# A change to a kernel

A Trainium2 kernel in raw Bass. Each change is traced through the code before it is run; then its result is given, and at the end why.

## The inputs

From the reference program:

~~~python
D_MODEL = 1024
BATCH = 1
SEQ = 256
DEPTH = 2
D_FF = 2816
NORM_EPS = 1e-6
NSA_HEADS = 8
NSA_KV_HEADS = 2
NSA_GROUP = NSA_HEADS // NSA_KV_HEADS
NSA_HEAD_DIM = 64
CMP_BLOCK = 32
CMP_STRIDE = 16
SEL_BLOCK = 64
SEL_TOPK = 16
WINDOW = 512
Q_BLOCK = 128
ROPE_THETA = 10000.0
FORCE_SCORE = 1e4
SSD_HEADS = 16
SSD_HEAD_DIM = 64
SSD_D_INNER = SSD_HEADS * SSD_HEAD_DIM
SSD_GROUPS = 2
SSD_STATE = 128
SSD_CONV = 4
SSD_CHUNK = 128
SSD_NORM_EPS = 1e-5
RWKV_HEAD_DIM = 64
RWKV_HEADS = D_MODEL // RWKV_HEAD_DIM
DECAY_LORA = 64
AAA_LORA = 64
GATE_LORA = 160
RWKV_GN_EPS = 64e-5
N_EVEN = (DEPTH + 1) // 2
N_ODD = DEPTH // 2
NSA_Q_W = NSA_HEADS * NSA_HEAD_DIM
NSA_KV_W = NSA_KV_HEADS * NSA_HEAD_DIM
SSD_XBC = SSD_D_INNER + 2 * SSD_GROUPS * SSD_STATE
IN_SPLITS = (NSA_Q_W, NSA_KV_W, NSA_KV_W, NSA_KV_W, NSA_KV_W, NSA_KV_W, NSA_KV_W,
             NSA_HEADS * 3, SSD_D_INNER, SSD_XBC, SSD_HEADS)
IN_WIDTH = sum(IN_SPLITS)
MIX_OUT_WIDTH = NSA_Q_W + SSD_D_INNER
def setup_inputs(seed=0):
    out = dict(first_inputs(seed))
    for name, value in second_inputs(seed + 1).items():
        if name != "x":
            out[name + "_2"] = value
    return out
def setup_inputs(seed=0):
    import zlib
    import numpy as np
    out = dict(_drawn_inputs(seed))
    spreads = {}
    factors = {'a_cmp_pe_k': 64.0,
     'a_cmp_pe_v': 8.0,
     'c_w1': 8.0,
     'c_w2': 8.0,
     'c_ln_b': 4.487,
     'gdn_norm_w_2': 64.0,
     'moe_group_b_2': 25.653,
     'moe_expert_b_2': 30.569}
    for name, (base, spread) in spreads.items():
        noise = np.random.default_rng([zlib.crc32(name.encode()), seed]).standard_normal(out[name].shape)
        drawn = base * np.exp(spread * noise) if base else spread * noise
        out[name] = __import__('jax').numpy.asarray(drawn.astype(out[name].dtype))
    for name, factor in factors.items():
        out[name] = (out[name] * factor).astype(out[name].dtype)
    return out
~~~

## The kernel

This version passes the check below. Parts that the changes do not touch are left out, as marked.

~~~python
from contextlib import ExitStack
import numpy as np
import concourse.bass as bass
import concourse.mybir as mybir
from concourse.alu_op_type import AluOpType as ALU
F32 = mybir.dt.float32
F32R = mybir.dt.float32r
ACT = mybir.ActivationFunctionType
AX = mybir.AxisListType.X
P = 128
D = 1024
T = 256
C = D // P
# ... lines 14 to 19 left out
FB = 256
# ... lines 21 to 28 left out
        self.at, self.parts, self.n, self.first = {}, [], 0, 0
# ... lines 30 to 33 left out
        self.at[name] = (self.n, a.shape[1])
# ... lines 35 to 47 left out
def shape_constants(pk, gains):
# ... lines 49 to 65 left out
    inv = (10000.0 ** (-np.arange(0, 64, 2, dtype=np.float32) / np.float32(64))).astype(np.float32)
# ... lines 67 to 86 left out
def lay_out(a):
# ... lines 88 to 90 left out
    def by_columns(w):
        for n in range(0, w.shape[1], FB):
            slots.append(columns_slot(w[:, n:n + FB]))
# ... lines 94 to 101 left out
    for layer in range(2):
# ... lines 103 to 131 left out
            pk.features("d_skip", np.repeat(a["b_d_skip"][0], 64))
            pk.features("ssd_norm", a["b_norm_w"][0])
# ... lines 134 to 145 stand in the diff
            lora = np.zeros((P, 2, D), np.float32)
            lora[:, 0], lora[:32, 1] = a["c_g2"][0][:P], a["c_g2"][0][P:]
            slots.append(lora.reshape(P, SLOT))
            by_rows(a["c_w_o"][0])
            for n in ("w0", "a0", "k_k", "k_a", "r_k", "ln_g", "ln_b"):
# ... lines 151 to 187 left out
        self.engine, self.stage, self.real = None, "", False
# ... lines 189 to 210 left out
    def up(self, name, *key):
        if not self.real:
            assert self.engine_of.setdefault(name, self.engine) == self.engine, name
            self.used_in.setdefault(name, set()).add(self.stage)
            self.raised.append((name, key))
            return None, 1
        return self.sems[name], 1
    def ge(self, name, *key):
        if not self.real:
            return None, 0
        return self.sems[name], self.values[name, key]
# ... lines 222 to 237 left out
    def take(self, e, key, *used_up, of=(4, 5, 6, 7)):
        b = of[self.turn % len(of)]
        self.turn += 1
        for signal in self.until.get(b, ()):
            e.wait_ge(*self.k.ge(*signal))
        self.until[b] = used_up
        self.place[key] = b
        return self.k.bank[b]
    def at(self, *key):
        return self.k.bank[self.place.get(key, 0)]
class Weights:
# ... lines 249 to 265 left out
    def take(self):
        self.to_use += 1
        return self.to_use - 1
# ... lines 269 to 272 left out
    def done(self, i, *signals):
        loc, mem, _ = self.where[i]
        self.load(loc, mem, *signals)
class Kernel:
    def __init__(self, nc, x_in, w_in, pack_in, out, n_slots, at, first):
# ... lines 278 to 282 left out
        self.up, self.ge = self.signals.up, self.signals.ge
# ... lines 284 to 286 left out
        sb = lambda n, s, t=F32: c.enter_context(nc.sbuf_tensor(n, s, t))
        self.ring = sb("weight_ring", [P, RING, SLOT])
# ... lines 289 to 292 left out
        self.unused = sb("unused_result", [P, 1])
        self.y_sums, self.y_part, self.y_dev, self.y_inv = (sb(m, [P, n]) for m, n in (("y_square_sums", 4), ("out_part", 2), ("out_deviation", 2), ("out_inverse", 2)))
# ... lines 295 to 301 stand in the diff
        self.weights = Weights(self, n_slots)
        for i in range(RING):
            self.weights.load(i, self.ring[:, i, :])
        self.stages = []
    def par(self, name, lo=0, n=None, rows=P):
        o, w = self.params_at[name]
        return self.pk[0:rows, o + lo:o + (w if n is None else lo + n)]
# ... lines 309 to 359 left out
        run("PE", self.tensor_program)
# ... lines 361 to 373 left out
        on = {"PE": block.tensor, "DVE": block.vector, "ACT": block.scalar, "POOL": block.gpsimd, "SP": block.sync}
# ... lines 375 to 379 left out
def halves(ps, m=2):
    return ps[:, :].rearrange("p (m t) -> p m t", m=m)
def column_half(w, n):
# ... lines 383 to 385 left out
class Stage:
# ... lines 387 to 393 left out
    def sb(self, name, shape, dtype=F32, stack=None):
        return (stack or self.mem).enter_context(self.k.nc.sbuf_tensor(f"{name}_{self.n}", shape, dtype))
    def begun(self):
        return (self.k.stages[self.n - 1].y_key(3),) if self.n else ()
    def begin(self, e):
        for signal in self.begun():
            e.wait_ge(*self.k.ge(*signal))
        if self.n == 1:
            e.wait_ge(self.k.params_in, 16)
# ... lines 403 to 408 left out
    def early_act(self, e):
        self.begin(e)
    def early_dve(self, e):
        self.begin(e)
    def early_pool(self, e):
        self.begin(e)
# ... lines 415 to 423 left out
        ps = k.banks.take(e, (self.n, key), ("deviation", self.n, key))
# ... lines 425 to 465 left out
    def back_act(self, e, scale=1.0):
# ... lines 467 to 483 left out
    def back_dve(self, e, gain, scale=1.0):
# ... lines 485 to 509 left out
    def product_buffers(self, stack, chunks=C, depth=3):
        self.x_r = self.sb(f"source_hi_lo{len(self.units)}", [P, 2, chunks, T], F32R, stack)
        self.w_r = self.sb(f"weight_hi_lo{len(self.units)}", [P, depth, 2, D], F32R, stack)
        self.depth, self.unit0 = depth, len(self.units)
    def plan_units(self, n_slots, half, on_pool=0):
        k = self.k
        for _ in range(n_slots):
            i = k.weights.take()
            for n in range(2):
                u = len(self.units)
                self.units.append((i, half(k.weights.mem(i), n), self.w_r[:, (u - self.unit0) % self.depth], u - self.depth if u - self.depth >= self.unit0 else None))
                if u - self.unit0 < on_pool:
                    self.on_pool.add(u)
            k.weights.done(i, self.lo_key(u))
# ... lines 524 to 527 left out
    def split_act(self, e, u):
        k = self.k
        i, src, w, before = self.units[u]
        e.wait_ge(*k.weights.landed(i))
        if before is not None:
            e.wait_ge(*k.ge("unit", self.n, before))
        e.activation(self.shaped(w[:, 0, :], src), src, ACT.Copy).then_inc(*k.up("weights_hi", self.n, u))
    def split_lo(self, e, u):
        k = self.k
        i, src, w, before = self.units[u]
        e.wait_ge(*k.ge("weights_hi", self.n, u))
        e.tensor_tensor(self.shaped(w[:, 1, :], src), src, self.shaped(w[:, 0, :], src).bitcast(F32), ALU.subtract).then_inc(*k.up(*self.lo_key(u)))
    def split_dve(self, e, u):
        if u not in self.on_pool:
            self.split_lo(e, u)
    def split_pool(self, e, u):
        if u in self.on_pool:
            self.split_lo(e, u)
    def source_act(self, e, tag, src, signals, free=None, bias=None):
        k = self.k
        for c in range(len(signals)):
            if free is not None and c == 0:
                e.wait_ge(*k.ge(*free))
            if signals[c] is not None:
                e.wait_ge(*k.ge(*signals[c]))
            if bias is None:
                e.activation(self.x_r[:, 0, c, :], src[:, c, :], ACT.Copy).then_inc(*k.up("source_hi", self.n, tag, c))
            else:
                e.activation(self.x_r[:, 0, c, :], src[:, c, :], ACT.Identity, bias=bias[:, c:c + 1]).then_inc(*k.up("source_hi", self.n, tag, c))
    def source_lo(self, e, tag, src, c, bias=None):
        k = self.k
        e.wait_ge(*k.ge("source_hi", self.n, tag, c))
        if bias is None:
            e.tensor_tensor(self.x_r[:, 1, c, :], src[:, c, :], self.x_r[:, 0, c, :].bitcast(F32), ALU.subtract).then_inc(*k.up("source_lo", self.n, tag, c))
        else:
            e.scalar_tensor_tensor(out=self.x_r[:, 1, c, :], in0=src[:, c, :], scalar=bias[:, c:c + 1], in1=self.x_r[:, 0, c, :].bitcast(F32),
                                   op0=ALU.add, op1=ALU.subtract).then_inc(*k.up("source_lo", self.n, tag, c))
    def source_dve(self, e, tag, src, chunks=C):
        for c in range(chunks):
            self.source_lo(e, tag, src, c)
# ... lines 568 to 571 left out
    def columns_pe(self, e, u, ps, tag=None):
        k, w = self.k, self.units[u][2]
        e.wait_ge(*k.ge(*self.lo_key(u)))
        for c in range(C):
            if tag is not None:
                e.wait_ge(*k.ge("source_lo", self.n, tag, c))
            cut = slice(c * P, (c + 1) * P)
            mm = self.mm3(e, ps, (w[:, 0, cut], w[:, 1, cut]), (self.x_r[:, 0, c, :], self.x_r[:, 1, c, :]), c == 0, c == C - 1)
        mm.then_inc(*k.up("unit", self.n, u))
    def out_rows_pe(self, e, first, tag, chunks=C):
# ... lines 582 to 594 left out
class Ffn(Stage):
# ... lines 596 to 603 left out
        self.x_r = self.sb("x_hi_lo", [P, 2, C, T], F32R)
# ... lines 605 to 643 left out
    def split_gate_up_act(self, e, j):
        k, n = self.k, self.n
        for m in range(2):
            src, hi, lo = self.gate_up_parts(j, m)
# ... lines 648 to 651 left out
    def split_gate_up_lo(self, e, j):
        k, n = self.k, self.n
        for m in range(2):
            src, hi, lo = self.gate_up_parts(j, m)
            e.wait_ge(*k.ge("weights_hi", n, "gate_up", j, m))
            e.tensor_tensor(lo, src, hi.bitcast(F32), ALU.subtract).then_inc(*k.up(*self.lo_key("gate_up", j, m)))
    def split_down_act(self, e, b, fc):
        k, n = self.k, self.n
        src, hi, lo = self.down_parts(b, fc)
# ... lines 661 to 664 left out
    def split_down_lo(self, e, b, fc):
        k, n = self.k, self.n
        src, hi, lo = self.down_parts(b, fc)
        e.wait_ge(*k.ge("weights_hi", n, "down", b, fc))
        e.tensor_tensor(lo, src, hi.bitcast(F32), ALU.subtract).then_inc(*k.up(*self.lo_key("down", b, fc)))
    def split_act(self, e, split):
        (self.split_gate_up_act if len(split) == 1 else self.split_down_act)(e, *split)
    def split_dve(self, e, split):
        (self.split_gate_up_lo if len(split) == 1 else self.split_down_lo)(e, *split)
    def early_act(self, e):
        self.begin(e)
        self.split_gate_up_act(e, 0)
# ... lines 677 to 735 left out
    def early_pool(self, e):
        self.begin(e)
        self.split_gate_up_lo(e, 0)
# ... lines 739 to 769 left out
        ps = [self.gate_up_bank(e, 0, q) for q in range(TT)]
# ... lines 771 to 788 left out
        ps = k.banks.take(e, (n, "x_sums"), ("x_deviation", n), of=(7,))
# ... lines 790 to 796 left out
        ps = k.banks.take(e, (n, "hidden_T", b), ("hidden_lo", n, b), of=(7,))
# ... lines 798 to 835 left out
class Conv(Stage):
    TAPS = 3
    def setup(self):
        k, K = self.k, self.TAPS
# ... lines 840 to 856 left out
    def early_act(self, e):
        self.begin(e)
        self.split_act(e, 0)
# ... lines 860 to 884 left out
    def dve(self, e):
        k, n, K = self.k, self.n, self.TAPS
# ... lines 887 to 915 left out
    def early_pool(self, e):
        self.begin(e)
        self.split_pool(e, 0)
    def pool(self, e):
        k, n, K = self.k, self.n, self.TAPS
# ... lines 921 to 927 left out
class Moe(Stage):
# ... lines 929 to 932 left out
    def setup(self):
        k, sb = self.k, self.sb
# ... lines 935 to 948 left out
        inner = ExitStack()
# ... lines 950 to 987 left out
        ps = k.banks.take(e, (n, "logits_T"), ("logits_T", n), of=(0,))
# ... lines 989 to 998 left out
        ps = k.banks.take(e, (n, "logits"), ("logits_biased", n), of=(1,))
# ... lines 1000 to 1030 left out
    def router_dve(self, e):
# ... lines 1032 to 1038 left out
        best, psel, m1, m2, g1, g2, top = (s[:, :, j:j + 1] for j in range(7))
        g2 = s[:, :, 5:6]
        tmp, grp, tmp2, els, e1, e2, rest, both = (s[:, :, 8 * j:8 * j + 8] for j in range(1, 9))
        ps = k.banks.at(n, "logits")[:, 0:T].rearrange("p (q f) -> p q f", q=TT)
# ... lines 1043 to 1093 left out
        (i_g, w_g), (i_u, w_u), _ = self.shared_slots[u // 2]
        ps = k.banks.take(e, (n, "shared", u), ("shared_hidden", n, u, 0), of=(4 + u % 3,))
# ... lines 1096 to 1128 left out
        ps = k.banks.take(e, (n, "ranks"), ("over_capacity", n), of=(7,))
# ... lines 1130 to 1137 left out
        ps = k.banks.at(n, "ranks")
# ... lines 1139 to 1183 left out
        ps = k.banks.take(e, (n, "gather", g, m), ("packed_h", n, g, m))
# ... lines 1185 to 1202 left out
        ps = k.banks.take(e, (n, "packed", p), ("packed_hidden", n, p))
# ... lines 1204 to 1228 left out
        ps = k.banks.take(e, (n, "turned", p), ("turned", n, p), ("place_gates", n, p), ("scatter", n, p))
# ... lines 1230 to 1238 left out
        ps = k.banks.at(n, "turned", p)
# ... lines 1240 to 1254 left out
        ps = k.banks.take(e, (n, "down", p, m), ("expert_lo", n, p, m))
# ... lines 1256 to 1462 left out
class Inverse:
# ... lines 1464 to 1466 left out
    def at(self, buf, nt, tag, nt_signal, t_free, nl_free):
        self.buf, self.nt, self.tag, self.nt_signal, self.t_free, self.nl_free = buf, nt, tag, nt_signal, t_free, nl_free
        return self
# ... lines 1470 to 1492 left out
        ps = k.banks.take(e, self.key("xt", l), ("inv_new_tt", *self.key(l)))
# ... lines 1494 to 1516 left out
    def dve(self, e, s):
# ... lines 1518 to 1525 left out
        elif s % 2 == 0:
            l, last = (s + 1) // 2, (s + 1) // 2 == len(self.levels) - 1
            e.wait_ge(*k.ge("inv_products", *self.key(l)))
            if not last:
                if l > 1:
                    e.wait_ge(*k.ge("inv_new_t", *self.key(l - 1)))
                e.tensor_tensor(b["t"][:, :, :], b["t"][:, :, :], heads4(k.banks.at(*self.key("tx", l))), ALU.subtract).then_inc(*k.up("inv_new_t", *self.key(l)))
            if l > 1:
                e.wait_ge(*k.ge("inv_new_tt", *self.key(l - 1)))
            e.tensor_tensor(b["tt"][:, :, :], b["tt"][:, :, :], heads4(k.banks.at(*self.key("xt", l))), ALU.subtract).then_inc(*k.up("inv_new_tt", *self.key(l)))
# ... lines 1536 to 1548 left out
class Modulation:
# ... lines 1550 to 1559 left out
    def fill(self, e, engine, pieces):
        done = self.written.get(engine, 0)
        for p in range(done, min(done + pieces, 2 * self.SLOTS + 1)):
            if engine == "PE":
                self.piece_pe(e, p)
            elif engine == "ACT" and p < 2 * self.SLOTS:
                self.piece_act(e, p)
            elif engine == "DVE" and p in (self.SLOTS, 2 * self.SLOTS):
                self.layer_dve(e, p // self.SLOTS - 1)
        self.written[engine] = min(done + pieces, 2 * self.SLOTS + 1)
# ... lines 1570 to 1590 left out
    def piece_act(self, e, p):
# ... lines 1592 to 1595 left out
        e.activation(k.mod_rows[:, p % 2, :], k.bank[1 + p % 2][:, 0:FB], ACT.Copy).then_inc(*k.up("mod_row", p))
    def layer_dve(self, e, i):
        k, mod, g = self.k, self.k.mod[i], self.k.gain
        part = lambda m: mod[:, m * C:(m + 1) * C]
        e.wait_ge(*k.ge("mod_column", (i + 1) * self.SLOTS - 1))
        e.tensor_tensor(mod[:, :], k.bank[0][:, 0:6 * C], k.par(f"ada_b{i}"), ALU.add).then_inc(*k.up("mod_summed", i))
# ... lines 1602 to 1606 left out
class Rwkv(Stage):
    KAPPA = float(np.exp(-0.5))
    LEVELS = (1, 2, 4, 8, 16, 32)
    def setup(self):
        k, sb, w = self.k, self.sb, self.k.weights
        self.r, self.kk_, self.v, self.sg, self.a = (sb(m, [P, C, T]) for m in ("r", "k", "v", "decay", "a"))
        self.g_hid, self.pend = sb("gate_hidden", [P, 2, T]), sb("chunk_decay", [P, C, 4])
        self.units = []
# ... lines 1615 to 1630 stand in the diff
        inner.close()
# ... lines 1632 to 1637 stand in the diff
        self.W, self.Stmp = isb("W", [P, 4, P]), isb("state_sum", [P, 4, P])
        inner.close()
        self.inverses = [Inverse(self, self.LEVELS, par) for par in range(2)]
        i = w.take()
        self.gate_w = (i, w.mem(i))
        self.out0 = len(self.units)
        self.product_buffers(self.mem)
        self.x_r_out = self.x_r
# ... lines 1646 to 1666 stand in the diff
            ps = k.banks.take(e, (n, tag, m), (empty, n, tag, m))
# ... lines 1668 to 1677 stand in the diff
            e.wait_ge(*k.weights.landed(i))
# ... lines 1679 to 1686 stand in the diff
            if h == 0:
                e.wait_ge(*k.weights.landed(i))
# ... lines 1689 to 1703 stand in the diff
        self.mod.fill(e, "PE", 99)
        self.heads_pe(e, "mean", k.y, ("y", n, 3), "y_less_mean")
        self.heads_pe(e, "var", self.a, ("y_squares", n), "y_var")
# ... lines 1707 to 1713 left out
        e.wait_ge(*k.ge("mod_summed", 1))
        self.out_rows_pe(e, self.out0, "out")
# ... lines 1716 to 1760 stand in the diff
        self.mod.fill(e, "ACT", 99)
        d, sq = self.sg, self.a
        self.use_out_buffers()
        self.split_act(e, self.out0)
        self.split_act(e, self.out0 + 1)
        e.wait_ge(*k.ge("y_less_mean", n, "mean", 3))
        e.activation(al(sq), al(d), ACT.Square).then_inc(*k.up("y_squares", n))
        e.wait_ge(*k.ge("y_var", n, "var", 3))
        e.activation(al(sq), al(sq), ACT.Ln).then_inc(*k.up("y_log", n))
        e.wait_ge(*k.ge("y_log", n))
        e.activation(al(sq), al(sq), ACT.Exp, scale=-0.5).then_inc(*k.up("y_inverse", n))
        self.source_act(e, "out", d, [("gated", n, c) for c in range(C)])
# ... lines 1773 to 1834 stand in the diff
        self.mod.fill(e, "DVE", 99)
        d, sq, y = self.sg, self.a, k.y
        self.use_out_buffers()
        self.split_dve(e, self.out0)
        self.split_dve(e, self.out0 + 1)
        for m in range(4):
            two = slice(2 * m, 2 * m + 2)
            e.wait_ge(*k.ge("head_sums", n, "mean", m))
            e.scalar_tensor_tensor(out=d[:, two, :], in0=halves(k.banks.at(n, "mean", m)), scalar=-1.0 / 64, in1=y[:, two, :], op0=ALU.mult, op1=ALU.add).then_inc(*k.up("y_less_mean", n, "mean", m))
        for m in range(4):
            two = slice(2 * m, 2 * m + 2)
            e.wait_ge(*k.ge("head_sums", n, "var", m))
            e.tensor_scalar(sq[:, two, :], halves(k.banks.at(n, "var", m)), 1.0 / 64, 64e-5, ALU.mult, ALU.add).then_inc(*k.up("y_var", n, "var", m))
        e.wait_ge(*k.ge("y_inverse", n))
        e.tensor_tensor(al(d), al(d), al(sq), ALU.mult).then_inc(*k.up("y_normed", n))
# ... lines 1850 to 1854 left out
            e.tensor_tensor(d[:, c, :], d[:, c, :], k.banks.at(n, "gate", c)[:, 0:T], ALU.mult).then_inc(*k.up("gated", n, c))
        self.source_dve(e, "out", d)
# ... lines 1857 to 1874 stand in the diff
            for q in range(TT):
                self.block_pool(e, sg, q)
        for c in range(C):
            e.wait_ge(*k.ge("y_affine", n, c))
            e.tensor_tensor(self.sg[:, c, :], self.sg[:, c, :], k.h[:, c, :], ALU.add).then_inc(*k.up("bonus_added", n, c))
# ... lines 1880 to 1882 left out
    MASKED = (("nt", "t", "A", "before64", -1.0), ("nl", "x", "A", "before64", 1.0), ("rb", "t", "R", "upto64", 1.0), ("rk", "x", "R", "upto64", 1.0))
    def it(self, sg, q):
        return 2 * sg + q
# ... lines 1886 to 1888 left out
    def block_pe(self, e, sg, q):
# ... lines 1890 to 1892 left out
        A, R = self.sg, self.r
        if it == 0:
            e.wait_ge(*k.ge("B", n))
            e.wait_ge(*k.ge("R", n))
# ... lines 1897 to 1901 left out
        for par in range(2):
            bf = self.bufs[par]
            for dst, L, Rh, mask, sign in self.MASKED:
# ... lines 1905 to 1909 left out
                mm.then_inc(*k.up("masked_product", n, it, par, dst))
        for par in range(2):
# ... lines 1912 to 1918 left out
        inv = [self.begin_inverse(par, it) for par in range(2)]
# ... lines 1920 to 1923 left out
        for j in (2 * q, 2 * q + 1):
            self.mod.fill(e, "PE", 2)
            s_now = self.S[j % 2]
            if j:
                ps = k.banks.take(e, (n, "AS", it, j), ("W", n, it, j))
                e.wait_ge(*k.ge("state", n, sg, j))
# ... lines 1930 to 1932 left out
            for par in range(2):
# ... lines 1934 to 1938 left out
                e.wait_ge(*k.ge(*inv[par].done()))
# ... lines 1940 to 1951 left out
            if j % 2:
# ... lines 1953 to 1955 left out
                for m in range(4):
# ... lines 1957 to 1962 left out
                    for par in range(2):
                        f = slice(par * 64, par * 64 + 64)
                        e.matmul(o[f], self.U[:, m, f], self.bufs[par]["rb"][:, m, :], start=False, stop=False, skip_group_check=True)
                        mm = e.matmul(o[f], self.tok["V"][:, m, f], self.bufs[par]["rk"][:, m, :], start=False, stop=par == 1, skip_group_check=True)
                mm.then_inc(*k.up("y_product", n, it))
# ... lines 1968 to 1974 stand in the diff
        for par in range(2):
            f = slice(par * 64, par * 64 + 64)
            e.wait_ge(*k.ge("lak_v", n, it, par))
            e.activation(self.lv[:, :, f], heads4(k.banks.at(n, "lv", it, par))[:, :, f], ACT.Copy).then_inc(*k.up("LakV", n, it, par))
        inv = [self.begin_inverse(par, it) for par in range(2)]
        for s in range(inv[0].steps):
            self.mod.fill(e, "ACT", 1)
            for v in inv:
                v.act(e, s)
        for j in (2 * q, 2 * q + 1):
            self.mod.fill(e, "ACT", 2)
            rows = slice((j % 2) * 64, (j % 2) * 64 + 64)
            for par in range(2):
# ... lines 1988 to 1991 left out
                e.activation(self.U_half[j % 2][rows, :, o], heads4(k.banks.at(n, "U", it, j, par))[rows, :, o], ACT.Copy).then_inc(*k.up("U_half", n, it, j, par))
            if j % 2:
                e.wait_ge(*k.ge("y_product", n, it))
                e.activation(k.y[:, 4 * sg:4 * sg + 4, q * P:(q + 1) * P], heads4(k.banks.at(n, "y", it)), ACT.Copy).then_inc(*k.up("y", n, it))
    def block_dve(self, e, sg, q):
        k, n, it = self.k, self.n, self.it(sg, q)
        tq = slice(q * P, (q + 1) * P)
        if it == 0:
            e.wait_ge(*k.ge("B", n))
        else:
            e.wait_ge(*k.ge("y", n, it - 1))
        for par in range(2):
            bf = self.bufs[par]
            for name, src in (("t", self.a), ("x", self.kk_)):
                e.tensor_scalar(bf[name][:, :, :], src[:, 4 * sg:4 * sg + 4, tq], self.rows_of(par), None, ALU.mult).then_inc(*k.up("head_rows", n, it, par, name))
            for dst, L, Rh, mask, sign in self.MASKED:
                e.wait_ge(*k.ge("masked_product", n, it, par, dst))
                e.scalar_tensor_tensor(out=bf[dst][:, :, :], in0=heads4(k.banks.at(n, dst, it, par)), scalar=sign, in1=four(k.par(mask)),
                                       op0=ALU.mult, op1=ALU.mult).then_inc(*k.up("masked", n, it, par, dst))
        inv = [self.begin_inverse(par, it) for par in range(2)]
# ... lines 2012 to 2015 left out
        for j in (2 * q, 2 * q + 1):
# ... lines 2017 to 2022 left out
            if j < 3:
                e.wait_ge(*k.ge("state_products", n, it, j))
                e.tensor_tensor(self.Stmp[:, :, :], heads4(k.banks.at(n, "S", it, j)), four(k.par("half_ones")), ALU.mult).then_inc(*k.up("state_sum", n, it, j, 0))
                e.wait_ge(*k.ge("state_sum", n, it, j, 0))
                if j:
                    e.wait_ge(*k.ge("state", n, sg, j))
# ... lines 2029 to 2032 left out
                e.tensor_tensor(s_next[:, :, :], self.Stmp[:, :, :], self.pend[:, 4 * sg:4 * sg + 4, j:j + 1].to_broadcast([P, 4, P]),
                                ALU.mult).then_inc(*k.up("state", n, sg, j + 1))
    def block_pool(self, e, sg, q):
# ... lines 2036 to 2042 left out
        for i in range(2):
            cols = k.par("cols_half", P * i, P).unsqueeze(1).to_broadcast([P, 4, P])
            e.tensor_tensor(self.R_half[i][:, :, :], self.r[:, 4 * sg:4 * sg + 4, tq], cols, ALU.mult).then_inc(*k.up("R_half", n, it, i))
        inv = [self.begin_inverse(par, it) for par in range(2)]
# ... lines 2047 to 2055 left out
class NsaSsd(Stage):
    TAPS, N_CMP, HEADS, DEEP = 4, 15, 16, 4
    SCALE = 64.0 ** -0.5
    def setup(self):
        k, w, K = self.k, self.k.weights, self.TAPS
# ... lines 2061 to 2071 left out
        self.x_r_in = self.x_r
# ... lines 2073 to 2101 left out
        sb = self.sb
# ... lines 2103 to 2139 left out
        ps = k.banks.take(e, (n, "rotate", u), ("rope_sin", n, u))
        e.wait_ge(*k.ge("qkv", n, u))
        e.matmul(ps[:, 0:T], k.par("turn"), self.roped(u), start=True, stop=True).then_inc(*k.up("rotated", n, u))
    def inputs_act(self, e):
        k, n, K = self.k, self.n, self.TAPS
# ... lines 2145 to 2174 left out
    def inputs_dve(self, e):
        k, n, K = self.k, self.n, self.TAPS
# ... lines 2177 to 2411 left out
        ps = k.banks.take(e, (n, "cumsum"), ("decay_less", n))
# ... lines 2413 to 2422 left out
        ps = k.banks.take(e, (n, "B_tok"), ("B_tok", n))
# ... lines 2424 to 2543 left out
        ps = k.banks.at(n, "cumsum")
# ... lines 2545 to 2577 left out
        self.x_r = self.x_r_in
# ... lines 2579 to 2581 left out
        self.x_r = self.x_r_out
# ... lines 2583 to 2585 left out
    def early_act(self, e):
        self.begin(e)
        self.split_act(e, 0)
# ... lines 2589 to 2592 left out
        self.x_r = self.x_r_in
# ... lines 2594 to 2600 left out
        self.x_r = self.x_r_out
# ... lines 2602 to 2607 left out
        self.x_r = self.x_r_in
# ... lines 2609 to 2614 left out
        self.x_r = self.x_r_out
# ... lines 2616 to 2619 left out
    def early_pool(self, e):
        self.begin(e)
        self.split_pool(e, 0)
# ... lines 2623 to 2627 left out
class Delta(Stage):
    TAPS, H = 4, 8
    LEVELS = (1, 2, 4, 8, 16, 32, 64)
    NAMES = ("nt", "attn", "t", "tt", "x", "nl", "dec", "k_tok", "vb", "kg", "qd", "state")
    def setup(self):
        k, K = self.k, self.TAPS
        sb = self.sb
# ... lines 2635 to 2637 left out
        inner = ExitStack()
        self.raw, self.taps = self.sb("qkv_raw", [P, 2, K - 1 + T], F32, inner), self.sb("qkv_taps", [P, 2, T], F32, inner)
        self.product_buffers(inner)
        self.x_r_in = self.x_r
# ... lines 2642 to 2646 left out
        inner = ExitStack()
# ... lines 2648 to 2666 left out
    def inputs_act(self, e):
        k, n, K = self.k, self.n, self.TAPS
# ... lines 2669 to 2689 left out
    def inputs_dve(self, e):
        k, n, K = self.k, self.n, self.TAPS
# ... lines 2692 to 2709 left out
        ps = k.banks.take(e, (n, "cumsum"), ("decay_less", n))
# ... lines 2711 to 2719 left out
        ps = k.banks.take(e, (n, tag, m), empty)
# ... lines 2721 to 2732 left out
        for x, dst in enumerate((self.q_T, self.k_T)):
# ... lines 2734 to 2756 left out
        ps = k.banks.at(n, "cumsum")
# ... lines 2758 to 2761 left out
        for x, (dst, s2) in enumerate(((self.q_T, float(P)), (self.k_T, 1.0))):
# ... lines 2763 to 2863 left out
        at = lambda m: heads4(k.banks.at(m, *key))
# ... lines 2865 to 2949 left out
        self.x_r = self.x_r_in
# ... lines 2951 to 2956 left out
        self.x_r = self.x_r_out
        self.out_rows_pe(e, self.out0, "out")
        self.back_pe(e)
    def early_act(self, e):
        self.begin(e)
        self.split_act(e, 0)
# ... lines 2963 to 2966 left out
        self.x_r = self.x_r_in
# ... lines 2968 to 2977 left out
        self.x_r = self.x_r_out
# ... lines 2979 to 2985 left out
        self.x_r = self.x_r_in
# ... lines 2987 to 2995 left out
        self.x_r = self.x_r_out
# ... lines 2997 to 3000 left out
    def early_pool(self, e):
        self.begin(e)
        self.split_pool(e, 0)
# ... lines 3004 to 3043 left out
~~~

## The check

Each version is built for the chip and then run in the instruction-level simulator with its race detector on. The run must end, and the outputs must be finite and agree with the reference within bounds. A version can fail by a data race, a semaphore race, a deadlock, NaN or inf, wrong values, a read of memory that it has not written, or a refusal by the build. The simulator fills memory that was never written with NaN and refuses most reads of bytes that still belong to an earlier tile. The race detector takes semaphore waits and drains, with what follows from them, as order. Queue order serves between TensorE's matmuls and transposes, except in the row-tile case below; on another engine it does not order a compute instruction's write after an earlier compute instruction's read, whatever the distance. It also counts as data races, when nothing orders them, two engines on one PSUM bank and 32-partition quadrant, reads included; two matmuls from different row tiles of one tiling mode into one bank and quadrant; and two Pool instructions in which different Q7 cores both read or both write the same 16 partitions, the cores being counted from each operand's start partition. A wait on an engine's compute instruction covers its earlier compute instructions. Most reads of SBUF or PSUM bytes last written under another tensor's name are refused, padding included.

## Change 1, to the kernel above

~~~diff
--- before.py
+++ after.py
@@ -134,12 +134,13 @@
         else:
             for n in range(6):
                 pk.features(f"mu{n}", a["c_mu"][0, n])
+            by_columns(a["c_w_k"][0])
             by_columns(np.concatenate([a["c_w1"][0], a["c_a1"][0]], 1))
             by_columns(a["c_g1"][0])
             lora = np.zeros((P, 2, D), np.float32)
             lora[:64, 0], lora[:64, 1] = a["c_w2"][0], a["c_a2"][0]
             slots.append(lora.reshape(P, SLOT))
-            for n in ("r", "k", "v"):
+            for n in ("r", "v"):
                 by_columns(a[f"c_w_{n}"][0])
             for i in range(2):
                 by_columns(a["ada_w_2"][i])
@@ -295,7 +296,6 @@
         self.flags = sb("overflows", [P, 2], mybir.dt.int32)
         self.cs = sb("silu_c", [P, C])
         self.mod = [sb(f"mod{i}", [P, 6 * C]) for i in range(2)]
-        self.mod_rows = sb("mod_rows", [P, 2, FB])
         self.gain = sb("mod_gain", [P, 2, 4, C])
         self.bank = [c.enter_context(nc.psum_tensor(f"bank{i}", [P, 512], F32)) for i in range(8)]
         self.banks = Banks(self)
@@ -1615,16 +1615,17 @@
         inner = ExitStack()
         isb = lambda m, s: self.sb(m, s, F32, inner)
         self.xx, self.m0, self.m1 = isb("x_shifted", [P, C, T]), isb("mixed0", [P, C, T]), isb("mixed1", [P, C, T])
-        self.hw, self.one_less = isb("lora_hidden", [P, 2, T]), isb("one_less_ka", [P, C])
-        self.product_buffers(inner, depth=2)
+        self.hw, self.one_less = self.m0[:, 0:2, :], isb("one_less_ka", [P, C])
+        self.product_buffers(inner, depth=3)
         self.x_r_in = self.x_r
+        self.plan_units(4, column_half, 1)
         s = [w.take() for _ in range(3)]
         self.lora = [(i, w.mem(i)) for i in s[:2]]
         w.done(s[0], ("lora_hidden", self.n, 1))
         w.done(s[1], ("lora_hidden", self.n, 3))
         self.lora.append((s[2], w.mem(s[2])))
         w.done(s[2], ("lora_out", self.n, 1, C - 1))
-        for _ in range(3):
+        for _ in range(2):
             self.plan_units(4, column_half)
         self.mod = Modulation(k, self.n)
         k.modulation = self.mod
@@ -1632,6 +1633,7 @@
         inner = ExitStack()
         self.tok = {m: isb(f"{m}_tokens", [P, 4, P]) for m in "BKV"}
         self.bufs = [{m: isb(f"{m}{par}", [P, 4, P]) for m in ("nt", "rb", "rk", "t", "tt", "x", "nl")} for par in range(2)]
+        k.mod_rows = isb("mod_rows", [P, 2, FB])
         self.lv, self.S = isb("LakV", [P, 4, P]), [isb(f"state{i}", [P, 4, P]) for i in range(2)]
         self.U = isb("U", [P, 4, P])
         self.U_half, self.V_half, self.R_half = ([isb(f"{m}_half{i}", [P, 4, P]) for i in range(2)] for m in "UVR")
@@ -1646,21 +1648,15 @@
         self.plan_units(1, row_half)
         w.done(i, ("gate_out", self.n, C - 1))
         self.plan_units(3, row_half)
-    MIXES = ((1, 0), (4, 1), (5, 0), (0, 1), (2, 0), (3, 1))
-    def mix_free(self, x):
-        n = self.n
-        return (None, None, ("lora_hidden", n, 0), ("lora_hidden", n, 1), ("lora_hidden", n, 3), ("source_lo", n, 0, C - 1))[x]
-    def mix_dve(self, e, x):
-        k, n = self.k, self.n
-        mu, b = self.MIXES[x]
-        if x == 0:
-            e.wait_ge(*k.ge("x_shifted", n, 1))
-        if self.mix_free(x) is not None:
-            e.wait_ge(*k.ge(*self.mix_free(x)))
-        for c in range(C):
-            e.scalar_tensor_tensor(out=(self.m0, self.m1)[b][:, c, :], in0=self.xx[:, c, :], scalar=k.par(f"mu{mu}")[:, c:c + 1], in1=k.h[:, c, :],
-                                   op0=ALU.mult, op1=ALU.add).then_inc(*k.up("mixed", n, x, c))
-    HIDDEN = ((0, 0, 0, 64, ACT.Tanh), (1, 0, 64, 64, ACT.Copy), (2, 1, 0, 128, ACT.Sigmoid), (2, 1, 128, 32, ACT.Sigmoid))
+    MU = (2, 1, 4, 5, 0, 3)
+    def mixed(self, x):
+        return (self.m0, self.sg, self.a, self.k.y, self.r, self.v)[x]
+    def mix_dve(self, e, x, c):
+        k = self.k
+        e.scalar_tensor_tensor(out=self.mixed(x)[:, c, :], in0=self.xx[:, c, :], scalar=k.par(f"mu{self.MU[x]}")[:, c:c + 1], in1=k.h[:, c, :],
+                               op0=ALU.mult, op1=ALU.add).then_inc(*k.up("mixed", self.n, x, c))
+    SOURCES = (0, 4, 5)
+    HIDDEN = ((1, 0, 0, 64, ACT.Tanh), (2, 0, 64, 64, ACT.Copy), (3, 1, 0, 128, ACT.Sigmoid), (3, 1, 128, 32, ACT.Sigmoid))
     def heads_pe(self, e, tag, src, signal, empty, lhs="half_ones"):
         k, n = self.k, self.n
         for m in range(4):
@@ -1668,10 +1664,17 @@
             if m == 0:
                 e.wait_ge(*k.ge(*signal))
             e.matmul(ps[:, :], k.par(lhs), src[:, 2 * m:2 * m + 2, :], start=True, stop=True).then_inc(*k.up("head_sums", n, tag, m))
+    def unit_pe(self, e, u):
+        k, n = self.k, self.n
+        ps = k.banks.take(e, (n, "unit", u), ("rkv", n, u))
+        self.columns_pe(e, u, ps[:, 0:T], u // 8 if u % 8 == 0 else None)
     def pe(self, e):
         k, n = self.k, self.n
         self.begin(e)
         self.norm_pe(e)
+        self.x_r = self.x_r_in
+        for u in range(8):
+            self.unit_pe(e, u)
         for h, (x, s, lo, m, fn) in enumerate(self.HIDDEN):
             i, w = self.lora[s]
             ps = k.banks.take(e, (n, "hidden", h), ("lora_act", n, h))
@@ -1679,8 +1682,9 @@
             for c in range(C):
                 if h < 3:
                     e.wait_ge(*k.ge("mixed", n, x, c))
-                mm = e.matmul(ps[0:m, 0:T], w[:, c * FB + lo:c * FB + lo + m], (self.m0, self.m1)[self.MIXES[x][1]][:, c, :], start=c == 0, stop=c == C - 1)
+                mm = e.matmul(ps[0:m, 0:T], w[:, c * FB + lo:c * FB + lo + m], self.mixed(x)[:, c, :], start=c == 0, stop=c == C - 1)
             mm.then_inc(*k.up("lora_hidden", n, h))
+        self.heads_pe(e, "kk", self.xx, ("kk_squared", n), "kk_sums")
         i, w = self.lora[2]
         for h in range(2):
             e.wait_ge(*k.ge("lora_act", n, h))
@@ -1689,15 +1693,9 @@
             for c in range(C):
                 ps = k.banks.take(e, (n, "lora", h, c), ("lora_sigmoid", n, h, c))
                 e.matmul(ps[:, 0:T], w[0:64, h * D + c * P:h * D + (c + 1) * P], self.hw[0:64, h, :], start=True, stop=True).then_inc(*k.up("lora_out", n, h, c))
-        self.x_r = self.x_r_in
-        for u in range(24):
-            ps = k.banks.take(e, (n, "unit", u), ("rkv", n, u))
-            self.columns_pe(e, u, ps[:, 0:T], u // 8 if u % 8 == 0 else None)
-        self.mod.fill(e, "PE", 5)
-        self.heads_pe(e, "kk", self.xx, ("kk_squared", n), "kk_sums")
-        self.mod.fill(e, "PE", 5)
-        self.heads_pe(e, "bonus", self.xx, ("rk_scaled", n, C - 1), "bonus")
-        self.mod.fill(e, "PE", 2)
+        for u in range(8, 24):
+            self.unit_pe(e, u)
+        self.heads_pe(e, "bonus", self.m0, ("rk_scaled", n, C - 1), "bonus")
         for sg in range(2):
             for q in range(TT):
                 self.block_pe(e, sg, q)
@@ -1716,45 +1714,62 @@
         self.back_pe(e)
     def use_out_buffers(self):
         self.x_r = self.x_r_out
+    def early_act(self, e):
+        self.begin(e)
+        self.split_act(e, 0)
+    def unit_act(self, e, u):
+        k, n, c = self.k, self.n, u % 8
+        if u + self.depth - 1 < 24:
+            self.split_act(e, u + self.depth - 1)
+        e.wait_ge(*k.ge("unit", n, u))
+        e.activation((self.kk_, self.r, self.v)[u // 8][:, c, :], k.banks.at(n, "unit", u)[:, 0:T], ACT.Copy).then_inc(*k.up("rkv", n, u))
     def act(self, e):
         k, n = self.k, self.n
         al = lambda x: x[:, :, :]
+        kk, inv, gs = self.m1, self.xx, self.sg
         e.activation(k.cs[:, :], k.par("c"), ACT.Silu).then_inc(*k.up("silu_c"))
         self.norm_act(e)
+        self.x_r = self.x_r_in
+        for u in range(1, self.depth - 1):
+            self.split_act(e, u)
+        self.source_act(e, 0, self.mixed(0), [("mixed", n, 0, c) for c in range(C)])
+        for u in range(8):
+            self.unit_act(e, u)
+            e.wait_ge(*k.ge("rkv", n, u))
+            e.activation(kk[:, u, :], self.kk_[:, u, :], ACT.Copy, scale=k.par("k_k")[:, u:u + 1]).then_inc(*k.up("kk_scaled", n, u))
+        e.wait_ge(*k.ge("mixed", n, 5, C - 1))
+        e.wait_ge(*k.ge("kk_scaled", n, C - 1))
+        e.activation(al(inv), al(kk), ACT.Square).then_inc(*k.up("kk_squared", n))
         for h, (x, s, lo, m, fn) in enumerate(self.HIDDEN):
+            if h == 2:
+                self.source_act(e, 1, self.mixed(4), [("mixed", n, 4, c) for c in range(C)], ("unit", n, 7))
             e.wait_ge(*k.ge("lora_hidden", n, h))
             e.activation((self.hw if h < 2 else self.g_hid)[0:m, h % 2, :], k.banks.at(n, "hidden", h)[0:m, 0:T], fn).then_inc(*k.up("lora_act", n, h))
         for h, (dst, bias) in enumerate(((self.sg, "w0"), (self.a, "a0"))):
             for c in range(C):
                 e.wait_ge(*k.ge("lora_out", n, h, c))
                 e.activation(dst[:, c, :], k.banks.at(n, "lora", h, c)[:, 0:T], ACT.Sigmoid, bias=k.par(bias)[:, c:c + 1]).then_inc(*k.up("lora_sigmoid", n, h, c))
-        self.x_r = self.x_r_in
-        for g, dst in enumerate((self.r, self.kk_, self.v)):
-            self.source_act(e, g, (self.m0, self.m1)[self.MIXES[3 + g][1]], [("mixed", n, 3 + g, c) for c in range(C)], ("unit", n, 8 * g - 1) if g else None)
-            if g == 0:
-                self.split_act(e, 0)
-            for c in range(C):
-                u = 8 * g + c
-                if u + 1 < 24:
-                    self.split_act(e, u + 1)
-                e.wait_ge(*k.ge("unit", n, u))
-                e.activation(dst[:, c, :], k.banks.at(n, "unit", u)[:, 0:T], ACT.Copy).then_inc(*k.up("rkv", n, u))
-        gs, kk, t3, t4 = self.m0, self.m1, self.xx, k.y
-        self.mod.fill(e, "ACT", 5)
-        e.wait_ge(*k.ge("sum_before", n))
-        e.activation(al(t4), al(t4), ACT.Exp, scale=-self.KAPPA).then_inc(*k.up("decay_before", n))
-        e.wait_ge(*k.ge("kk_scaled", n, C - 1))
-        e.activation(al(t3), al(kk), ACT.Square).then_inc(*k.up("kk_squared", n))
-        e.wait_ge(*k.ge("kk_sums", n, "kk", 3))
-        e.activation(al(t3), al(t3), ACT.Ln, scale=65536.0).then_inc(*k.up("kk_log", n))
-        e.wait_ge(*k.ge("kk_log", n))
-        e.activation(al(t3), al(t3), ACT.Exp, scale=-0.5).then_inc(*k.up("kk_inverse", n))
-        self.mod.fill(e, "ACT", 5)
-        e.wait_ge(*k.ge("A", n))
-        e.activation(al(t4), al(gs), ACT.Exp, scale=self.KAPPA).then_inc(*k.up("growth", n))
-        e.wait_ge(*k.ge("K", n))
-        e.activation(al(t3), al(gs), ACT.Exp, scale=-self.KAPPA).then_inc(*k.up("decay", n))
-        self.mod.fill(e, "ACT", 2)
+        for u in range(8, 24):
+            if u == 16:
+                self.source_act(e, 2, self.mixed(5), [("mixed", n, 5, c) for c in range(C)], ("unit", n, 15))
+            self.unit_act(e, u)
+            if u == 8:
+                e.wait_ge(*k.ge("kk_sums", n, "kk", 3))
+                e.activation(al(inv), al(inv), ACT.Ln, scale=65536.0).then_inc(*k.up("kk_log", n))
+            elif u == 9:
+                e.wait_ge(*k.ge("kk_log", n))
+                e.activation(al(inv), al(inv), ACT.Exp, scale=-0.5).then_inc(*k.up("kk_inverse", n))
+            elif u == 10:
+                e.wait_ge(*k.ge("log_sums", n, C - 1))
+                e.activation(al(k.h), al(gs), ACT.Exp, scale=self.KAPPA).then_inc(*k.up("growth", n))
+            elif u == 11:
+                e.activation(al(k.y), al(gs), ACT.Exp, scale=-self.KAPPA).then_inc(*k.up("decay", n))
+            elif u in (12, 13):
+                if u == 12:
+                    e.wait_ge(*k.ge("one_less", n))
+                    e.wait_ge(*k.ge("lora_sigmoid", n, 1, C - 1))
+                for c in range(4 * (u - 12), 4 * (u - 12) + 4):
+                    e.activation(self.m0[:, c, :], self.a[:, c, :], ACT.Identity, scale=k.par("k_a")[:, c:c + 1], bias=self.one_less[:, c:c + 1]).then_inc(*k.up("k_factor", n, c))
         for sg in range(2):
             for q in range(TT):
                 self.block_act(e, sg, q)
@@ -1773,62 +1788,79 @@
         for u in range(self.out0, self.out0 + 6):
             self.split_act(e, u + 2)
         self.back_act(e)
+    def unit_dve(self, e, u):
+        if u + self.depth - 1 < 24:
+            self.split_dve(e, u + self.depth - 1)
     def dve(self, e):
         k, n = self.k, self.n
         h, al = k.h, lambda x: x[:, :, :]
+        kk, inv, gs, growth, decay, factor = self.m1, self.xx, self.sg, k.h, k.y, self.m0
+        sg, a, r, v, kx = self.sg, self.a, self.r, self.v, self.kk_
+        chunks = lambda x: x[:, :, :].rearrange("p c t -> p (c t)").rearrange("p (b t) -> p b t", t=64)
         self.norm_dve(e, k.par("a1_gain2"))
         e.wait_ge(*k.ge("h_scaled", n, C - 1))
         e.tensor_tensor(self.xx[:, :, 1:], h[:, :, 0:T - 1], h[:, :, 1:], ALU.subtract).then_inc(*k.up("x_shifted", n, 0))
         e.tensor_scalar(self.xx[:, :, 0:1], h[:, :, 0:1], -1.0, None, ALU.mult).then_inc(*k.up("x_shifted", n, 1))
-        for x in range(4):
-            self.mix_dve(e, x)
+        e.wait_ge(*k.ge("x_shifted", n, 1))
         self.x_r = self.x_r_in
-        for g in range(3):
-            self.source_dve(e, g, (self.m0, self.m1)[self.MIXES[3 + g][1]])
-            if g == 0:
-                self.split_dve(e, 0)
-            for c in range(C):
-                u = 8 * g + c
-                if u + 1 < 24:
-                    self.split_dve(e, u + 1)
-            if g < 2:
-                self.mix_dve(e, 4 + g)
-        gs, kk, t3, t4 = self.m0, self.m1, self.xx, k.y
-        sg, a, r, v, kx = self.sg, self.a, self.r, self.v, self.kk_
-        self.mod.fill(e, "DVE", 5)
-        e.wait_ge(*k.ge("rkv", n, 23))
-        for c in range(C):
-            e.tensor_tensor_scan(gs[:, c, :], k.par("not_first64"), sg[:, c, :], 0.0, ALU.mult, ALU.add).then_inc(*k.up("log_sums", n, c))
-            e.tensor_scalar(kk[:, c, :], kx[:, c, :], k.par("k_k")[:, c:c + 1], None, ALU.mult).then_inc(*k.up("kk_scaled", n, c))
+        for c in range(C + 2):
+            if c < C:
+                self.mix_dve(e, 0, c)
+            if c >= 2:
+                self.source_lo(e, 0, self.mixed(0), c - 2)
+        for u in range(1, self.depth - 1):
+            self.split_dve(e, u)
+        e.tensor_scalar(self.one_less[:, :], k.par("k_a"), -1.0, 1.0, ALU.mult, ALU.add).then_inc(*k.up("one_less", n))
+        for u in range(8):
+            self.unit_dve(e, u)
+            for x in range(5 * u, 5 * u + 5):
+                self.mix_dve(e, 1 + x // C, x % C)
+        self.source_dve(e, 1, self.mixed(4))
         for m in range(4):
             e.wait_ge(*k.ge("head_sums", n, "kk", m))
-            e.tensor_scalar(t3[:, 2 * m:2 * m + 2, :], halves(k.banks.at(n, "kk", m)), 1e-24, None, ALU.max).then_inc(*k.up("kk_sums", n, "kk", m))
-        self.mod.fill(e, "DVE", 5)
-        e.wait_ge(*k.ge("kk_inverse", n))
-        e.scalar_tensor_tensor(out=al(kk), in0=al(kk), scalar=256.0, in1=al(t3), op0=ALU.mult, op1=ALU.mult).then_inc(*k.up("kk", n))
-        e.wait_ge(*k.ge("kk", n))
-        e.wait_ge(*k.ge("decay_before", n))
-        e.scalar_tensor_tensor(out=al(sg), in0=al(kk), scalar=-1.0, in1=al(t4), op0=ALU.mult, op1=ALU.mult).then_inc(*k.up("A", n))
-        e.tensor_scalar(self.one_less[:, :], k.par("k_a"), -1.0, 1.0, ALU.mult, ALU.add).then_inc(*k.up("one_less", n))
-        e.wait_ge(*k.ge("one_less", n))
+            e.tensor_scalar(inv[:, 2 * m:2 * m + 2, :], halves(k.banks.at(n, "kk", m)), 1e-24, None, ALU.max).then_inc(*k.up("kk_sums", n, "kk", m))
         for c in range(C):
-            e.tensor_scalar(t3[:, c, :], a[:, c, :], k.par("k_a")[:, c:c + 1], self.one_less[:, c:c + 1], ALU.mult, ALU.add).then_inc(*k.up("k_factor", n, c))
-        e.wait_ge(*k.ge("k_factor", n, C - 1))
-        e.tensor_tensor(al(kx), al(kx), al(t3), ALU.mult).then_inc(*k.up("k_scaled", n))
-        e.wait_ge(*k.ge("k_scaled", n))
-        e.tensor_tensor(al(t3), al(r), al(kx), ALU.mult).then_inc(*k.up("rk", n))
-        e.wait_ge(*k.ge("rk", n))
-        for c in range(C):
-            e.tensor_scalar(t3[:, c, :], t3[:, c, :], k.par("r_k")[:, c:c + 1], None, ALU.mult).then_inc(*k.up("rk_scaled", n, c))
+            e.wait_ge(*k.ge("lora_sigmoid", n, 0, c))
+            e.tensor_tensor_scan(gs[:, c, :], k.par("not_first64"), sg[:, c, :], 0.0, ALU.mult, ALU.add).then_inc(*k.up("log_sums", n, c))
+        for u in range(8, 24):
+            if u == 16:
+                self.source_dve(e, 2, self.mixed(5))
+            self.unit_dve(e, u)
+            if u == 10:
+                e.wait_ge(*k.ge("kk_inverse", n))
+                e.scalar_tensor_tensor(out=al(kk), in0=al(kk), scalar=256.0, in1=al(inv), op0=ALU.mult, op1=ALU.mult).then_inc(*k.up("kk", n))
+            elif u == 12:
+                e.wait_ge(*k.ge("kk", n))
+                e.wait_ge(*k.ge("decay", n))
+                e.scalar_tensor_tensor(out=chunks(sg)[:, :, 1:], in0=chunks(kk)[:, :, 1:], scalar=-1.0, in1=chunks(decay)[:, :, 0:63], op0=ALU.mult, op1=ALU.mult).then_inc(*k.up("A", n, 0))
+                e.tensor_scalar(chunks(sg)[:, :, 0:1], chunks(kk)[:, :, 0:1], -1.0, None, ALU.mult).then_inc(*k.up("A", n, 1))
+            elif u == 13:
+                e.wait_ge(*k.ge("k_factor", n, C - 1))
+                e.tensor_tensor(al(a), al(a), al(growth), ALU.mult).then_inc(*k.up("a_grown", n))
+            elif u == 14:
+                e.wait_ge(*k.ge("a_grown", n))
+                e.tensor_tensor(al(a), al(a), al(kk), ALU.mult).then_inc(*k.up("B", n))
+            elif u == 15:
+                e.tensor_tensor(al(kx), al(kx), al(factor), ALU.mult).then_inc(*k.up("k_scaled", n))
+            elif u in (17, 18):
+                if u == 17:
+                    e.wait_ge(*k.ge("k_scaled", n))
+                for c in range(4 * (u - 17), 4 * (u - 17) + 4):
+                    e.wait_ge(*k.ge("rkv", n, 8 + c))
+                    e.scalar_tensor_tensor(out=factor[:, c, :], in0=r[:, c, :], scalar=k.par("r_k")[:, c:c + 1], in1=kx[:, c, :], op0=ALU.mult, op1=ALU.mult).then_inc(*k.up("rk_scaled", n, c))
+            elif u == 19:
+                e.wait_ge(*k.ge("rk_scaled", n, C - 1))
+                e.tensor_tensor(al(kx), al(kx), al(growth), ALU.mult).then_inc(*k.up("K", n))
+            elif u == 20:
+                e.tensor_tensor(al(r), al(r), al(decay), ALU.mult).then_inc(*k.up("R", n))
+            elif u == 21:
+                e.tensor_copy(self.pend[:, :, :], decay[:, :, 63:T:64]).then_inc(*k.up("chunk_decay", n))
         for m in range(4):
+            e.wait_ge(*k.ge("rkv", n, 16 + 2 * m + 1))
+            if m == 0:
+                e.wait_ge(*k.ge("K", n))
             e.wait_ge(*k.ge("head_sums", n, "bonus", m))
             e.tensor_tensor(h[:, 2 * m:2 * m + 2, :], v[:, 2 * m:2 * m + 2, :], halves(k.banks.at(n, "bonus", m)), ALU.mult).then_inc(*k.up("bonus", n, "bonus", m))
-        e.wait_ge(*k.ge("growth", n))
-        e.tensor_tensor(al(kx), al(kx), al(t4), ALU.mult).then_inc(*k.up("K", n))
-        self.mod.fill(e, "DVE", 2)
-        e.wait_ge(*k.ge("decay", n))
-        e.tensor_tensor(al(r), al(r), al(t3), ALU.mult).then_inc(*k.up("R", n))
-        e.tensor_copy(self.pend[:, :, :], t3[:, :, 63:T:64]).then_inc(*k.up("chunk_decay", n))
         for sg_ in range(2):
             for q in range(TT):
                 self.block_dve(e, sg_, q)
@@ -1857,18 +1889,12 @@
         for u in range(self.out0, self.out0 + 6):
             self.split_dve(e, u + 2)
         self.back_dve(e, k.par("a1_gain3"), 1.0)
+    def early_pool(self, e):
+        self.begin(e)
+        self.split_pool(e, 0)
     def pool(self, e):
         k, n = self.k, self.n
-        al = lambda x: x[:, :, :]
-        gs, kk, t4, a = self.m0, self.m1, k.y, self.a
-        e.wait_ge(*k.ge("log_sums", n, C - 1))
-        e.tensor_tensor(al(t4), al(gs), al(self.sg), ALU.subtract).then_inc(*k.up("sum_before", n))
-        e.wait_ge(*k.ge("k_factor", n, C - 1))
-        e.tensor_tensor(al(a), al(kk), al(a), ALU.mult).then_inc(*k.up("b", n))
-        e.wait_ge(*k.ge("b", n))
-        e.wait_ge(*k.ge("growth", n))
-        e.tensor_tensor(al(a), al(a), al(t4), ALU.mult).then_inc(*k.up("B", n))
-        e.wait_ge(*k.ge("chunk_decay", n))
+        e.wait_ge(*k.ge("bonus", n, "bonus", 3))
         for i in range(2):
             e.memset(self.U_half[i][:, :, :], 0.0).then_inc(*k.up("U_zeros", n, i))
         for sg in range(2):
@@ -1968,7 +1994,7 @@
     def block_act(self, e, sg, q):
         k, n, it = self.k, self.n, self.it(sg, q)
         if it == 0:
-            e.wait_ge(*k.ge("chunk_decay", n))
+            e.wait_ge(*k.ge("bonus", n, "bonus", 3))
         for name in "BKV":
             e.wait_ge(*k.ge("turned_tokens", n, it, name))
             e.activation(self.tok[name][:, :, :], heads4(k.banks.at(n, name, it)), ACT.Copy).then_inc(*k.up("tokens", n, it, name))
~~~

### Trace

1. The hunks in order.
 - `lay_out`: four k slots come first, then w1/a1, g1, lora, r, v, ada.
 - Kernel: `mod_rows` leaves the permanent space.
 - `setup`: `hw` is a view of `m0`, depth is 3, and four k slots are planned with `on_pool` 1, then two groups without it.
 - Block buffers: `k.mod_rows` now stands after `bufs`.
 - Mixes go to `m0, sg, a, k.y, r, v`; `HIDDEN` is renumbered.
 - PE: k units, hidden, kk sums, lora, units 8 to 23, bonus. Twelve early mod pieces are gone on each of PE, ACT and DVE.
 - ACT and DVE: the elementwise work is spread between units; `decay_before` is gone, and A has two parts.
 - Pool: `early_pool` splits unit 0; its arithmetic moves to DVE. Pool and ACT blocks start at bonus 3.

2. Are the weights matched? k has 1024/256 = 4 slots and 8 units, 0 to 7. Three takes follow, then r is 8 to 15 and v 16 to 23. `(self.kk_, self.r, self.v)[u // 8]` agrees. `MU` gives k 2, w 1, a 4, g 5, r 0, v 3, as the old pairs did. `5 * u` to `5 * u + 4` covers 0 to 39, so x is 1 to 5 with every c.

3. Does `hw` overwrite `m0` too early? ACT writes it after `lora_hidden` 0. PE reached that after unit 0, which waited `source_lo` 0 for all eight chunks, each after its `source_hi`. Both readers of `m0` are finished. ACT rewrites `m0` at u = 12 after the last `lora_out`, so PE has read `hw`.

4. Mix buffers reused: `sg` and `a` receive sigmoids only after `lora_out`, behind the hidden matmuls. `r` is both source and result. Unit 8 waits all `source_lo` 1 chunks before `rkv` 8, and unit 16 does so for `v`. `k.y` is last read by hidden 3, which ACT waited for before writing `decay`. `xx` is overwritten after `mixed` 5, 7, the last mix.

5. The chain on DVE. The scan writes `gs` in place over `sg`. ACT makes growth at u = 10 and decay at 11. A waits decay, so ACT's reads of `gs` are over. The old exponent was the sum before t. The new A uses `decay[0:63]` for positions 1 to 63 of each 64 block and 1 for position 0, the same value. `a_grown`, B, `k_scaled`, `rk_scaled` and K each wait for what they read or overwrite. `k_factor` is ka·a + 1 − ka, as before. Bonus overwrites `h` after K has read growth.

6. Can the waits circle? At u = 0 ACT splits 2, then waits unit 0, and unit 0's lo comes from Pool. DVE at u = 13 splits 15 before it waits `k_factor` 7. ACT at 13 waits unit 13, whose lo came at DVE u = 11. At 16 the source waits unit 15, whose lo exists. PE banks 4 to 7 rotate: hidden 0 to 3 wait `rkv` 4 to 7, kk sums wait `lora_act` 0 to 3, and lora waits `kk_sums`. Nothing circles. The r0 load must not depend on hidden 3; `RING` is left out.

7. Block memory laid over input memory: first writes are by DVE after the bonus sums, and by ACT and Pool after bonus 3. Bonus follows PE unit 23, all splits and both readers of `m0`. B's completion is waited at the first DVE block, which covers the last read of `m1`. `block_pe` waits R, issued after K, A and B on DVE.

8. `mod_rows` after closing: tokens take 6 KiB and `bufs` 28 KiB, so it stands at 34 to 36 KiB. The out buffers are 16 KiB of x_r and three 8 KiB weight slots, so it falls in weight slot 2. The first write there is `split_act(out0 + 2)`, after the gated chunks. Those follow the mean sums, which PE issues after its `fill(e, "PE", 99)`. The reads are ordered. The removed fills are 5, 5, 2 on all three engines.

9. Space: the input phase grows by 8 KiB of weight buffer less 2 KiB of `hw`, and 2 KiB of permanent space is returned. The total cannot be formed.

10. Unit 0 on Pool: who protects the ring slot? Units 0 and 1 are the two halves of slot k0. `if u - self.unit0 < on_pool` puts only unit 0 on Pool. After the inner loop u is 1, and `k.weights.done(i, self.lo_key(u))` hands over one signal, DVE's lo of unit 1. Pool's `split_lo` of unit 0 reads `src` in the same slot. Does DVE lo 1 follow it? DVE waits `weights_hi` 1, the norm, and `source_hi` 0. ACT issues `split_act(1)` after the norm with `before` None, since 1 − 3 is below `unit0`. Its source waits name `mixed`. Neither queue waits a PE unit or Pool before lo 1. PE unit 0 waits Pool's lo, but its result is waited only later, in `unit_act(0)`.

11. Might norm supply the edge? The old `early_pool` only began the stage, and the old `pool` first waited `log_sums`, so Pool had no part in this stage's norm. Printed lines give the refill DMA no order after Pool's read. `Weights.load` and `lo_key` are left out, and an extra wait there would be a cover. A late Pool need not occur in time; the detector counts waits. In the old code every unit was split on DVE, and lo 1 covered lo 0.

12. Forecast: arithmetic, aliases and unit schedule hold. The weak place is the refill of slot k0, released by DVE's unit 1 while Pool reads unit 0's half. That makes a data race the likeliest first failure. The doubt is in the omitted load code.

Verdict before the run: it fails with a data race (chance of passing: 47 in 100).

### Result

The version failed with a data race.

~~~text
RaceCondition: Single-core race (core 0)
WRITE(weight_ring) without proper synchronization with prior op READ(weight_ring) which is Pool instruction #35, but this WRITE is only synchronized with Pool instructions through #34. The current op is SDMA packets on HWDGE queue of SP (qSPDynamicHW) engines 0,1,2,3,4,5,6,7,8,9,10,11,12,13,14,15 (#131 on engine 0).
Prior Instruction I-34160 :  PL TensorTensor wait:S[weights_hi]>=239 out=[dt.float32r@weight_hi_lo0_4_set+1024:[[6144, 128], [1, 1024]]] in=[dt.float32@weight_ring_set+4096:[[12288, 128], [256, 8], [1, 128]], dt.float32@weight_hi_lo0_4_set:[[6144, 128], [1, 1024]]] op=AluOpType.subtract  update:S[weights_lo_p]++1
Current Instruction I-34785 :  SP DMACopy wait:S[weights_lo]>=231 out=[dt.float32@weight_ring_set+4096:[[12288, 128], [1, 2048]]] in=[dt.float32@weight_slots_set+33554432:[[2048, 128], [1, 2048]]] queue=qSPDynamicHW mode=Copy oob_is_err=True cce_op=AluOpType.bypass single_packet=False ant_dge_precooked=True  update:S[slot_in2]+=16
~~~

## Trying a fix

Steps 10 to 12 found this fault. `weight_ring_set+4096` is ring slot 2, holding k0. Pool I-34160 is unit 0's subtract, raising `weights_lo_p`; SP I-34785 waits only `weights_lo>=231`, hence Pool #34. `plan_units` must release a slot on both halves' keys.

~~~diff
--- before.py
+++ after.py
@@ -521,5 +521,5 @@
                 if u - self.unit0 < on_pool:
                     self.on_pool.add(u)
-            k.weights.done(i, self.lo_key(u))
+            k.weights.done(i, self.lo_key(u - 1), self.lo_key(u))
     def lo_key(self, u):
         return "weights_lo_p" if u in self.on_pool else "weights_lo", self.n, u
~~~

Each planned slot now refills after the low parts of both halves, so Pool's read precedes the DMA. `done` already accepts several signals. Pool's unit 0 waits only the stage start and `weights_hi` 0, so no cycle appears, and where both keys belong to DVE the added wait is redundant. No memory is added. The risks are the left-out body of `load` and a later fault in the rearranged arithmetic or the moved `mod_rows`. Chance of passing: 79 in 100.

The patched version passed the check.

The pass confirms that the two keys together order the refill after both halves' reads, and it bears out the reading that `done` takes several signals, although `load` is left out. The patch cures the fault and keeps Pool's split of unit 0. Where both keys are DVE's, the earlier one adds no order. The helper is shared, so the slots of its other callers also wait on both keys; no message shows a fault in those stages, and the kernel before the change passed with them. The patched version was not run on a chip.

## Why change 1 failed

The deciding rule is the check's: semaphore waits and drains give order, with what follows from them, and a wait on an engine's compute instruction covers that engine's earlier compute ones. Another engine's read is covered only if a further wait reaches it. Before the change the same `done` line was enough, because `on_pool=0` left both halves on DVE.

The Trainium skill's "Trainium Architecture — The Big Picture" calls unsynchronised access to one memory a real hazard. A chip would compute a wrong low part if Pool ran later than the refill. Pool's read starts early in the stage, so whether that ever occurs is not run.

The trace in hindsight. Step 10 decided it, and step 11 rightly found no edge through the norm.

Recounted: four k slots give units 0 to 7. `mod_rows` stands at 34 to 36 KiB inside weight slot 2, at 32 to 40 KiB. For unit 1, `before` is None because 1 − 3 is below 0.

Both steps rested on the left-out `Weights.load` and `lo_key`, and the message settles that doubt: the refill carried no wait on Pool's signal. The patched version keeps the aliases, the buffer sizes and the schedule, so its pass also settles for this check the load doubt of step 6 and the open space total of step 9.

To carry over. When one of several reads of a shared weight slot moves to another engine, check that the slot's refill waits on signals that between them follow every reader, since a wait on the last unit's engine says nothing of the other engine's read unless that engine has, directly or through other waits, waited for it first.
